# A change to a kernel

A Trainium2 kernel in raw Bass. Each change is traced through the code before it is run; then its result is given, and at the end why.

## The inputs

From the reference program:

~~~python
D_MODEL = 1024
BATCH = 1
SEQ = 256
DEPTH = 2
CHUNK = 64
D_MIX = D_MODEL
HEAD_DIM = 64
LRU_WIDTH = D_MIX // 4
LRU_BLOCKS = 4
LRU_BLOCK_W = LRU_WIDTH // LRU_BLOCKS
LRU_CONV = 4
LRU_C = 8.0
SWA_HEADS = (D_MIX // 4) // HEAD_DIM
SWA_KV_HEADS = 2
SWA_GROUP = SWA_HEADS // SWA_KV_HEADS
SWA_WINDOW = 128
SWA_WIN_CHUNKS = SWA_WINDOW // CHUNK
DIFF_HEADS = (D_MIX // 2) // (2 * HEAD_DIM)
DIFF_VDIM = 2 * HEAD_DIM
Q_BLOCK = 128
REL_BUCKETS = 32
REL_MAX_DIST = 128
N_BIAS_HEADS = SWA_HEADS + DIFF_HEADS
D_FF = 2816
EPS = 1e-6
NEG_INF = -1e30
IN_SPLITS = (
    LRU_WIDTH,
    LRU_WIDTH,
    SWA_HEADS * HEAD_DIM,
    SWA_KV_HEADS * HEAD_DIM,
    SWA_KV_HEADS * HEAD_DIM,
    DIFF_HEADS * 2 * HEAD_DIM,
    DIFF_HEADS * 2 * HEAD_DIM,
    DIFF_HEADS * DIFF_VDIM,
)
D_IN = sum(IN_SPLITS)
IN_OFFSETS = tuple(int(v) for v in np.cumsum(IN_SPLITS)[:-1])
kernel_name = 'hybrid_parallel_heads_streaming_encoder'
~~~

The reference program's inputs, by name, type and shape:

~~~text
x: float32 [1, 256, 1024]
rel_bias: float32 [32, 8]
ffn1_norm_pre: float32 [2, 1024]
ffn1_norm_post: float32 [2, 1024]
ffn1_w_gate: float32 [2, 1024, 2816]
ffn1_w_up: float32 [2, 1024, 2816]
ffn1_w_down: float32 [2, 2816, 1024]
mix_norm_pre: float32 [2, 1024]
mix_norm_post: float32 [2, 1024]
w_in: float32 [2, 1024, 2560]
w_out: float32 [2, 1024, 1024]
lru_conv_w: float32 [2, 4, 256]
lru_conv_b: float32 [2, 256]
lru_w_a: float32 [2, 4, 64, 64]
lru_b_a: float32 [2, 256]
lru_w_x: float32 [2, 4, 64, 64]
lru_b_x: float32 [2, 256]
lru_lambda: float32 [2, 256]
swa_sinks: float32 [2, 4]
diff_lambda_q1: float32 [2, 64]
diff_lambda_k1: float32 [2, 64]
diff_lambda_q2: float32 [2, 64]
diff_lambda_k2: float32 [2, 64]
diff_head_gain: float32 [2, 4, 128]
ffn2_norm_pre: float32 [2, 1024]
ffn2_norm_post: float32 [2, 1024]
ffn2_w_gate: float32 [2, 1024, 2816]
ffn2_w_up: float32 [2, 1024, 2816]
ffn2_w_down: float32 [2, 2816, 1024]
~~~

## The kernel

This version passes the check below. Parts that the changes do not touch are left out, as marked.

~~~python
import math
from contextlib import ExitStack
import numpy as np
import concourse.bass as bass
from concourse import mybir
F32 = mybir.dt.float32
F32R = mybir.dt.float32r
I32 = mybir.dt.int32
ALU = mybir.AluOpType
ACT = mybir.ActivationFunctionType
AX = mybir.AxisListType.X
P = 128
L, S, D, FF = 2, 256, 1024, 2816
NT = S // P
KT = D // P
PAIRS = FF // (2 * P)
UC = 2 * P
HD = 64
HALF = D // 2
EPS = 1e-6
SCALE = HD ** -0.5
NEG = -1e30
RING = 5
LAG = 2
FFN_ORDER = []
# ... lines 26 to 29 left out
TAIL = tuple(range(PAIRS - 1 - LAG, PAIRS))
FFN_ORDER += [("down", pair_) for pair_ in TAIL]
FFN_UNITS = len(FFN_ORDER)
assert FFN_UNITS == 3 * PAIRS
LRU_X, LRU_G, SWQ, SWKV, DQ, DK, DV = "lru_x", "lru_g", "swq", "swkv", "dq", "dk", "dv"
COLUMN = {LRU_X: 0, LRU_G: 256, SWQ: 512, SWKV: 768, DQ: 1024, DK: 1536, DV: 2048}
IN_ORDER = ((DV, 0), (DV, 1), (LRU_X, 0), (DQ, 0), (DK, 0), (DQ, 1), (DK, 1), (SWQ, 0), (SWKV, 0), (LRU_G, 0))
IN_UNITS = len(IN_ORDER)
U_LRU_X, U_DQ0, U_DK0, U_DQ1, U_DK1, U_SWQ, U_SWKV, U_LRU_G = range(2, 10)
OUT_KT = (4, 6, 0, 2)
OUT_A, OUT_B, OUT_LRU, OUT_SWA = range(4)
OUT_UNITS = len(OUT_KT)
MIX_UNITS = IN_UNITS + OUT_UNITS
LAYER_UNITS = 2 * FFN_UNITS + MIX_UNITS
ALL_UNITS = L * LAYER_UNITS
STAGES = 3 * L
JOBS = 3
JOB_A, JOB_B, JOB_SWA = 0, 1, 2
JOB_KT = (4, 6, 2)
SHIFTS = 384
PC_CONV = 0
PC_CB, PC_BA, PC_BX, PC_LAM = 8, 10, 12, 14
PC_N = 16
N_PARAMS = 4 + 2 + 4 + 4 + 2
GELU_C = math.sqrt(2.0 / math.pi)
POST, PRE = 0, 1
def stage_unit(s, n):
    l, part = divmod(s, 3)
    return l * LAYER_UNITS + (0, FFN_UNITS, FFN_UNITS + MIX_UNITS)[part] + n
def ffn_unit(s, kind, pair):
    return stage_unit(s, FFN_ORDER.index((kind, pair)))
def last_unit(s):
    return stage_unit(s, (MIX_UNITS if s % 3 == 1 else FFN_UNITS) - 1)
def ffn_number(s):
    return 2 * (s // 3) + (1 if s % 3 == 2 else 0)
def pair_number(s, i):
    return ffn_number(s) * (PAIRS - 1) + i - 1
def hid_number(s, i):
    return ffn_number(s) * PAIRS + i
def tile_number(l, u, t):
    return 2 * (l * (IN_UNITS - U_LRU_X) + u - U_LRU_X) + t
def lambda_start(l):
    return 0.8 - 0.6 * math.exp(-0.3 * l)
def quarter(s, t, h):
    return 4 * s + 2 * t + h
def root_number(s, t, kind):
    if s == 0:
        return t
    return 4 * s - 2 + (t if s == STAGES else 2 * t + kind)
class Chain:
    def __init__(self, eng, sem):
        self.eng, self.sem, self.n = eng, sem, 0
    def link(self, ins):
        self.n += 1
        ins.then_inc(self.sem, 1)
        self.eng.wait_ge(self.sem, self.n)
def program(nc, a, consts, out):
    ctx = ExitStack()
    with ctx:
        def sb(name, shape, dt=F32):
            return ctx.enter_context(nc.sbuf_tensor(name, shape, dt))
        def sem(name):
            return ctx.enter_context(nc.semaphore(name))
        ring_base = (nc.sbuf_base + 31) // 32 * 32
        raw = sb("raw", [P, RING, 2048])
        wlo = nc.alloc_sbuf_tensor_at("wlo", [P, RING, 2048], F32R, offset=ring_base)
        whi = sb("whi", [P, RING, 2048], F32R)
        xT = sb("xT", [P, KT, 2, S], F32R)
        yT = sb("yT", [P, KT, 2, S], F32R)
# ... lines 99 to 133 left out
        rs = sb("rs", [P, 2, 2])
        rw = sb("rw", [P, 2, 2])
        epsb = sb("epsb", [P, 1])
        nw = sb("nw", [P, 4, 4])
        sm = sb("sm", [P, 16, 8])
        UP = ctx.enter_context(nc.psum_tensor("UP", [P, 2048], F32))
        Y = ctx.enter_context(nc.psum_tensor("Y", [P, 2048], F32))
        shifts = nc.dram_tensor("shift_rows", [8, SHIFTS], F32, kind="Internal").ap()
        scratch = nc.dram_tensor("shift_scratch", [8, P, SHIFTS], F32, kind="Internal").ap()
        x_loaded = [[sem(f"x_loaded{t}{h}") for h in range(2)] for t in range(NT)]
        ones_set, gain_loaded, gain_spread = sem("ones_set"), sem("gain_loaded"), sem("gain_spread")
        consts_loaded, ident_loaded = sem("consts_loaded"), sem("ident_loaded")
        vec_done, vec_copied, vec_stored, vec_spread, shifted_loaded = (
            sem(n) for n in ("vec_done", "vec_copied", "vec_stored", "vec_spread", "shifted_loaded"))
        bias_ready = sem("bias_ready")
        raw_loaded = [sem(f"raw_loaded{i}") for i in range(RING)]
        first_loaded, first_hi, first_lo = sem("first_loaded"), sem("first_hi"), sem("first_lo")
        hi_ready, lo_ready, unit_used = sem("hi_ready"), sem("lo_ready"), sem("unit_used")
        pre_loaded, post_loaded, params_loaded = sem("pre_loaded"), sem("post_loaded"), sem("params_loaded")
        y_banks, y_squared, y_weighed = sem("y_banks"), sem("y_squared"), sem("y_weighed")
        x_half, x_squared = sem("x_half"), sem("x_squared")
        root_base, root_ready = sem("root_base"), sem("root_ready")
        xs_ready, xs_turned, xT_hi, xT_lo = sem("xs_ready"), sem("xs_turned"), sem("xT_hi"), sem("xT_lo")
        tok_first, tok_tanh, tok_hid, tok_turned = (sem(n) for n in ("tok_first", "tok_tanh", "tok_hid", "tok_turned"))
        gate_low, up_low = sem("gate_low"), sem("up_low")
        gate_sum, up_sum = sem("gate_sum"), sem("up_sum")
        gate_tanh, swished = sem("gate_tanh"), sem("swished")
        hid_ready, hid_hi, hid_lo = sem("hid_ready"), sem("hid_hi"), sem("hid_lo")
        first_tile, tile_copied, values_copied = (sem(n) for n in ("first_tile", "tile_copied", "values_copied"))
        keys_turned, keys_copied = sem("keys_turned"), sem("keys_copied")
        scores_done, logits_ready = sem("scores_done"), sem("logits_ready")
        exp_done, weights_ready = sem("exp_done"), sem("weights_ready")
        turned, turned_copied = sem("turned"), sem("turned_copied")
        att_done, att_squared, att_ready = sem("att_done"), sem("att_squared"), sem("att_ready")
        attT_done, mix_hi, mix_lo = sem("attT_done"), sem("mix_hi"), sem("mix_lo")
        sp_abs, sp_exp, sp_ready = sem("sp_abs"), sem("sp_exp"), sem("sp_ready")
        conv_ready, gates_done, gates_tanh = sem("conv_ready"), sem("gates_done"), sem("gates_tanh")
# ... lines 171 to 175 left out
        def cols(k, w):
            return w[:, k % RING, :].rearrange("p (k n) -> p k n", k=KT)
        def rows(k, w):
            return w[:, k % RING, :].rearrange("p (k n) -> p k n", k=2)
        def bank(ps, b, lo=0, hi=512):
            return ps[:, 512 * b + lo:512 * b + hi]
        def feature_half(h):
            return slice(HALF * h, HALF * h + HALF)
        def hidden(i):
            r = i % 4
            return yT[:, 2 * r:2 * r + 2, :, :]
        def wait_y_bank(eng, s, b):
            if b < 2 * NT - 1:
                eng.wait_ge(y_banks, s * (2 * NT - 1) + b + 1)
            else:
                eng.wait_ge(unit_used, last_unit(s) + 1)
        def wait_tile_copied(eng, l, u, t):
            eng.wait_ge(tile_copied, tile_number(l, u, t) + 1)
        ones = hid[0:1, 0, 0:P]
        FIRST_GAIN = bank(UP, 2), bank(UP, 3)
# ... lines 196 to 199 left out
        def maps_hi(t):
            return t[:, 0:1024].rearrange("p (m s) -> p m s", m=4)
        def maps_lo(t):
            return t[:, 1024:1536].rearrange("p (m s) -> p m s", m=4)
        SCORE_BANKS = (bank(Y, 0), bank(Y, 1), bank(Y, 2), bank(Y, 3))
        TURN_HI = (bank(UP, 2), bank(UP, 2), UP[:, 0:1024])
        TURN_LO = (bank(UP, 3), bank(UP, 3), bank(UP, 2))
        VALUES = (bank(UP, 2), bank(UP, 2), bank(UP, 0))
        OUT_TURNED = (bank(UP, 3), bank(UP, 3), bank(UP, 3))
        GATES = (bank(UP, 2), bank(UP, 3))
        KEYS = bank(Y, 0)
        @block.sync
        def _(sp):
            def row(t, l):
                return t[l:l + 1, :].rearrange("a n -> (a n)").partition_broadcast(P)
            def load(k, dst, src):
                if k >= RING:
                    sp.wait_ge(unit_used, k - RING + 1)
                sp.dma_start(dst, src).then_inc(raw_loaded[k % RING], 16)
            def load_cols(k, w, l, col):
                load(k, cols(k, raw), w[l].rearrange("(k p) n -> p k n", p=P)[:, :, col:col + UC])
            def load_rows(k, w, l, kt):
                load(k, rows(k, raw), w[l, kt * P:(kt + 2) * P, :].rearrange("(k p) n -> p k n", p=P))
            def load_pre(s):
                if s:
                    sp.wait_ge(xs_ready, quarter(s - 1, 1, 1) + 1)
                l, part = divmod(s, 3)
                sp.dma_start(gains[:, 0, :], row(a[("ffn1_norm_pre", "mix_norm_pre", "ffn2_norm_pre")[part]], l)).then_inc(pre_loaded, 16)
            def load_post(s):
                if s:
                    sp.wait_ge(y_weighed, 4 * s)
                l, part = divmod(s, 3)
                sp.dma_start(gains[:, 1, :], row(a[("ffn1_norm_post", "mix_norm_post", "ffn2_norm_post")[part]], l)).then_inc(post_loaded, 16)
# ... lines 233 to 246 left out
            def mixer(s):
                l = s // 3
                for u, (kind, part) in enumerate(IN_ORDER):
                    load_cols(stage_unit(s, u), a["w_in"], l, COLUMN[kind] + UC * part)
                    if u == 7:
                        load_post(s)
                    if u == 8:
                        load_pre(s + 1)
                for n, kt in enumerate(OUT_KT):
                    load_rows(stage_unit(s, IN_UNITS + n), a["w_out"], l, kt)
            def load_x(t):
                for h in range(2):
                    sp.dma_start(x[:, t, feature_half(h)], a["x"][0, t * P:(t + 1) * P, feature_half(h)]).then_inc(x_loaded[t][h], 16)
# ... lines 260 to 262 left out
            for h in range(2):
                sp.dma_start(cols(0, raw)[:, 4 * h:4 * h + 4, :],
                             a["ffn1_w_gate"][0, HALF * h:HALF * h + HALF, 0:UC].rearrange("(k p) n -> p k n", p=P)).then_inc(raw_loaded[0] if h else first_loaded, 16)
            load_x(1)
            load_cols(1, a["ffn1_w_up"], 0, 0)
            for s in range(STAGES):
                if s % 3 == 1:
                    mixer(s)
                else:
                    ffn(s, 2 if s == 0 else 0)
            for t in range(NT):
                for h in range(2):
                    sp.wait_ge(x_half, quarter(STAGES - 1, t, h) + 1)
                    sp.dma_start(out[0, t * P:(t + 1) * P, feature_half(h)], x[:, t, feature_half(h)]).then_inc(out_done, 16)
            sp.wait_ge(out_done, 16 * 2 * NT)
        @block.gpsimd
        def _(pool):
            G = nc.gpsimd
            def row(t, l):
                return t[l:l + 1, :].rearrange("a n -> (a n)").partition_broadcast(P)
            def small_parameters(l):
                if l:
                    pool.wait_ge(x_half, quarter(3 * l - 2, 1, 1) + 1)
                pool.wait_ge(pad_zero, 1)
                for i, name in enumerate(("lru_conv_b", "lru_b_a", "lru_b_x", "lru_lambda")):
                    pool.dma_start(par[:, PC_CB + 2 * i:PC_CB + 2 * i + 2].unsqueeze(2),
                                   a[name].rearrange("l (t p) -> l p t", p=P)[l:l + 1].rearrange("a p t -> p t a"),
                                   allow_slow_non_contiguous=True).then_inc(params_loaded, 16)
                for t in range(2):
                    pool.dma_start(par[:, PC_CONV + 4 * t:PC_CONV + 4 * t + 4].unsqueeze(2),
                                   a["lru_conv_w"][l:l + 1, :, t * P:(t + 1) * P].rearrange("a j p -> p j a"),
                                   allow_slow_non_contiguous=True).then_inc(params_loaded, 16)
                for i, name in enumerate(("lru_w_a", "lru_w_x")):
                    for h in range(2):
                        pool.dma_start(lruw[HD * h:HD * h + HD, :, i, HD * h:HD * h + HD],
                                       a[name].rearrange("l (t h) k j -> l h k t j", h=2)[l, h]).then_inc(params_loaded, 16)
                for i, name in enumerate(("diff_lambda_q1", "diff_lambda_q2", "diff_lambda_k1", "diff_lambda_k2")):
                    pool.dma_start(lamv[:, HD * i:HD * i + HD], row(a[name], l)).then_inc(params_loaded, 16)
                pool.dma_start(sink[:, :], row(a["swa_sinks"], l)).then_inc(params_loaded, 16)
                pool.dma_start(hgain[:, :], row(a["diff_head_gain"].rearrange("l h e -> l (h e)"), l)).then_inc(params_loaded, 16)
            pool.dma_start(onehot[:, :], consts["onehot"][:, :]).then_inc(consts_loaded, 16)
            pool.dma_start(table[:, :], a["rel_bias"][:, :]).then_inc(consts_loaded, 16)
            pool.wait_ge(vec_copied, 1)
            pool.dma_start(shifts[:, :], vec[:, :]).then_inc(vec_stored, 16)
            pool.wait_ge(hi_ready, 8)
            small_parameters(0)
            pool.wait_ge(hi_ready, 12)
            pool.wait_ge(vec_stored, 16)
            pool.dma_start(scratch[:, :, :], shifts[:, :].unsqueeze(1).to_broadcast([8, P, SHIFTS])).then_inc(vec_spread, 16)
            pool.wait_ge(vec_spread, 16)
            pool.dma_start(bias[:, :, :], bass.AP(scratch.tensor, P - 1, [[SHIFTS - 1, P], [P * SHIFTS, 8], [1, S]]))\
                .then_inc(shifted_loaded, 16)
            pool.wait_ge(shifted_loaded, 16)
            nc.gpsimd.memset(bias[0:HD, :, P + HD:S], NEG)
            nc.gpsimd.memset(bias[0:HD, 0:4, 0:HD], NEG)
            nc.gpsimd.memset(bias[HD:P, 0:4, 0:P], NEG).then_inc(bias_ready, 1)
            for l in range(1, L):
                pool.wait_ge(hi_ready, stage_unit(3 * l - 1, 14))
                small_parameters(l)
        @block.tensor
        def _(pe):
            def unit_ready(k):
                pe.wait_ge(hi_ready, k + 1)
                pe.wait_ge(lo_ready, k + 1)
            def keep_clock(n):
                for _ in range(n):
                    nc.tensor.matmul(bank(Y, 1, 0, P), ident[:, :], ident[:, :], start=True, stop=True)
            def feature_unit(b, k):
                h, o = cols(k, whi), cols(k, wlo)
                pe.wait_ge(hi_ready, k + 1)
                for c in range(2):
                    for kt in range(KT):
                        nc.tensor.matmul(bank(UP, b + c), h[:, kt, c * P:c * P + P], xT[:, kt, :, :].rearrange("p h s -> p (h s)"),
                                         start=kt == 0, stop=False, skip_group_check=True)
                pe.wait_ge(lo_ready, k + 1)
                for c in range(2):
                    for kt in range(KT):
# ... lines 340 to 342 left out
            def token_rows(k, parts, t, b, first, last):
                h, o = rows(k, whi), rows(k, wlo)
                for n, (act_hi, act_lo) in enumerate(parts):
                    for stat, mov, start, stop in ((act_hi, h, first and n == 0, False), (act_hi, o, False, False),
                                                   (act_lo, h, False, last and n == len(parts) - 1)):
                        mm = nc.tensor.matmul(bank(Y, 2 * t + b), stat[:, t * P:(t + 1) * P],
                                              mov[:, n, 512 * b:512 * b + 512], start=start, stop=stop)
                return mm
            def both_banks(k, parts, t, first=False, steps=range(6)):
                h, o = rows(k, whi), rows(k, wlo)
                for step in steps:
                    n, product = divmod(step, 3)
                    act_hi, act_lo = parts[n]
                    stat, mov = ((act_hi, h), (act_hi, o), (act_lo, h))[product]
                    for b in range(2):
                        mm = nc.tensor.matmul(bank(Y, 2 * t + b), stat[:, t * P:(t + 1) * P],
                                              mov[:, n, 512 * b:512 * b + 512], start=first and step == 0, stop=False)
                return mm
            def turn(s, t, h):
                pe.wait_ge(xs_ready, quarter(s, t, h) + 1)
                for kt in range(4 * h, 4 * h + 4):
                    tr = nc.tensor.transpose(UP[:, 1024 * t + P * kt:1024 * t + P * kt + P],
                                             xs[:, t, kt * P:(kt + 1) * P], ident[:, :])
                tr.then_inc(xs_turned, 1)
            def token_pair(s, t, first_signal):
                k = stage_unit(s, 0)
                assert k % RING + 1 < RING
                tok, dst = slice(t * P, t * P + P), bank(Y, 2 * t).rearrange("p (u n) -> p u n", u=2)
                def both(w, kt):
                    return w[:, k % RING:k % RING + 2, UC * kt:UC * kt + UC]
                if t == 0:
                    pe.wait_ge(hi_ready, k + 2)
                    pe.wait_ge(lo_ready, k + 2)
                for half in range(2):
                    part = range(4 * half, 4 * half + 4)
                    pe.wait_ge(xT_hi, quarter(s, t, half) + 1)
                    for kt in part:
                        nc.tensor.matmul(dst, xT[:, kt, 0, tok], both(whi, kt), start=kt == 0, stop=False)
                    for kt in part:
                        nc.tensor.matmul(dst, xT[:, kt, 0, tok], both(wlo, kt), start=False, stop=False)
                for kt in range(KT):
                    if kt % 4 == 0:
                        pe.wait_ge(xT_lo, quarter(s, t, kt // 4) + 1)
                    mm = nc.tensor.matmul(dst, xT[:, kt, 1, tok], both(whi, kt), start=False, stop=kt == KT - 1)
                mm.then_inc(unit_used if t else first_signal, 2)
            def first_unit(t):
                dst, tok = bank(Y, 2 * t, 0, UC), slice(t * P, t * P + P)
                h, o = cols(0, whi), cols(0, wlo)
                for half in range(2):
                    part = range(4 * half, 4 * half + 4)
                    pe.wait_ge(hi_ready if half else first_hi, 1)
                    pe.wait_ge(xT_hi, quarter(0, t, half) + 1)
                    for kt in part:
# ... lines 396 to 403 left out
            def second_unit(t):
                dst, tok = bank(Y, 2 * t, UC, 2 * UC), slice(t * P, t * P + P)
                h, o = cols(1, whi), cols(1, wlo)
                pe.wait_ge(hi_ready, 2)
                for part in range(2):
                    for kt in range(KT):
                        nc.tensor.matmul(dst, xT[:, kt, part, tok], h[:, kt, :], start=kt == part == 0, stop=False)
                pe.wait_ge(lo_ready, 2)
                for kt in range(KT):
                    mm = nc.tensor.matmul(dst, xT[:, kt, 0, tok], o[:, kt, :], start=False, stop=kt == KT - 1)
                mm.then_inc(unit_used if t else tok_first, 1)
# ... lines 415 to 431 left out
            def enter(s, first_signal):
                turn(s, 0, 1)
                token_pair(s, 0, first_signal)
                for h in range(2):
                    turn(s, 1, h)
                token_pair(s, 1, first_signal)
            def ffn(s):
                f = ffn_number(s)
                def hidden_parts(i):
                    return [(hidden(i)[:, n, 0, :], hidden(i)[:, n, 1, :]) for n in range(2)]
                def hidden_ready(i):
                    pe.wait_ge(hid_lo, hid_number(s, i) + 1)
                def gate_unit(i):
                    k = ffn_unit(s, "gate", i)
                    if i > 1:
                        pe.wait_ge(gate_sum, pair_number(s, i - 1) + 1)
                    feature_unit(0, k)
                def up_unit(i):
                    k = ffn_unit(s, "up", i)
                    if i > 1:
                        pe.wait_ge(up_sum, pair_number(s, i - 1) + 1)
                    feature_unit(2, k)
                def turn_first_pair():
                    for t in range(NT):
                        pe.wait_ge(tok_hid, 2 * f + t + 1)
                        for c in range(2):
                            tr = nc.tensor.transpose(bank(Y, 0, S * c + P * t, S * c + P * t + P),
                                                     hid[:, t, c * P:(c + 1) * P], ident[:, :])
                    tr.then_inc(tok_turned, 1)
# ... lines 461 to 502 left out
                def operands(r, part):
                    if j == JOB_SWA:
                        return swq[:, r, :], swk[:, r, :]
                    head = r + (2 if j == JOB_B else 0)
                    return dqk[:, head, :], dqk[:, 4 + head, :]
# ... lines 508 to 519 left out
            def turn_keys(l):
                wait_tile_copied(pe, l, U_SWKV, 1)
                pe.wait_ge(logits_ready, 2 * (l * JOBS + JOB_B) + 2)
                for t in range(NT):
                    for h in range(2):
                        tr = nc.tensor.transpose(KEYS[:, S * h + P * t:S * h + P * t + P], kdup[:, t, P * h:P * h + P], ident[:, :])
                tr.then_inc(keys_turned, 1)
            def turn_weights(l, j):
                pe.wait_ge(weights_ready, l * JOBS + j + 1)
                n = 4 if j == JOB_SWA else 2
                for m in range(n):
                    for s in range(2):
                        nc.tensor.transpose(TURN_HI[j][:, P * (2 * m + s):P * (2 * m + s) + P],
                                            maps_hi(prob)[:, 4 - n + m, s * P:(s + 1) * P], ident[:, :])
                for m in range(n):
                    tr = nc.tensor.transpose(TURN_LO[j][:, P * m:P * m + P], maps_lo(prob)[:, 4 - n + m, :], ident[:, :])
                tr.then_inc(turned, 1)
# ... lines 537 to 554 left out
            def turn_output(l, j):
                pe.wait_ge(att_ready, l * JOBS + j + 1)
                for t in range(NT):
                    for f in range(2):
                        tr = nc.tensor.transpose(OUT_TURNED[j][:, (2 * f + t) * P:(2 * f + t) * P + P], att[:, 2 * t + f, :],
                                                 ident[:, :])
                tr.then_inc(attT_done, 1)
            def lru_gates(l):
                pe.wait_ge(conv_ready, l + 1)
                for g in range(2):
                    for t in range(2):
                        mm = nc.tensor.matmul(GATES[g][:, S * t:S * t + S], lruw[:, t, g, :], lru_conv[:, t, :],
                                              start=True, stop=True)
                mm.then_inc(gates_done, 1)
# ... lines 569 to 587 left out
                def out_unit(n):
                    return stage_unit(s, IN_UNITS + n)
                def mixed(n):
                    kt = OUT_KT[n]
                    return [(yT[:, kt + i, 0, :], yT[:, kt + i, 1, :]) for i in range(2)]
                def out_ready(n, order):
                    unit_ready(out_unit(n))
                    pe.wait_ge(mix_lo, l * OUT_UNITS + order)
# ... lines 596 to 657 left out
        def _(act):
            A = nc.scalar
            def split(k):
                if k >= ALL_UNITS:
                    return
                act.wait_ge(raw_loaded[k % RING], (k // RING + 1) * 16)
                if k >= RING:
                    act.wait_ge(unit_used, k - RING + 1)
                A.activation(whi[:, k % RING, :], raw[:, k % RING, :], ACT.Copy).then_inc(hi_ready, 1)
            def split_first(h):
                act.wait_ge(raw_loaded[0] if h else first_loaded, 16)
                part = slice(1024 * h, 1024 * h + 1024)
                A.activation(whi[:, 0, part], raw[:, 0, part], ACT.Copy).then_inc(hi_ready if h else first_hi, 1)
            def square_y(s, t, b):
                wait_y_bank(act, s - 1, 2 * t + b)
                A.activation(junk[:, feature_half(b)], bank(Y, 2 * t + b), ACT.Square,
                             accum_out=ss[:, t, POST, b:b + 1]).then_inc(y_squared, 1)
            def square_x(s, t, h):
                if s:
                    act.wait_ge(x_half, quarter(s - 1, t, h) + 1)
                else:
                    act.wait_ge(x_loaded[t][h], 16)
                A.activation(junk[:, feature_half(h)], x[:, t, feature_half(h)], ACT.Square,
                             accum_out=ss[:, t, PRE, h:h + 1]).then_inc(x_squared, 1)
            def norm_root(s, t, kind):
                factor = 1.0 if kind == PRE or (s - 1) % 3 == 1 else 0.5
                if kind == POST:
                    act.wait_ge(y_squared, quarter(s - 1, t, 1) + 1)
                else:
                    act.wait_ge(x_squared, quarter(s, t, 1) + 1)
                act.wait_ge(root_base, root_number(s, t, kind) + 1)
                A.activation(root[:, t, kind:kind + 1], ss[:, t, kind, 1:2], ACT.Sqrt, scale=1.0 / (D * factor * factor),
                             bias=base_sum[:, t, kind:kind + 1]).then_inc(root_ready, 1)
            def turned_hi(s, t, h):
                act.wait_ge(xs_turned, quarter(s, t, h) + 1)
                A.activation(xT[:, 4 * h:4 * h + 4, 0, t * P:t * P + P],
                             bank(UP, 2 * t + h).rearrange("p (k s) -> p k s", k=4), ACT.Copy).then_inc(xT_hi, 1)
            def load_root_table():
                act.wait_ge(eps_set, 1)
                A.activation(nw[:, 3, 3:4], epsb[:, :], ACT.Sqrt)
            def enter_first():
                for t in range(NT):
                    for h in range(2):
                        square_x(0, t, h)
                    norm_root(0, t, PRE)
                    if t == 0:
                        split_first(0)
                        turned_hi(0, 0, 0)
                        turned_hi(0, 0, 1)
                        split_first(1)
                split(1)
                for h in range(2):
                    turned_hi(0, 1, h)
            def enter(s):
                for t in range(NT):
                    square_y(s, t, 0)
                    if t:
                        turned_hi(s, 0, 0)
                    square_y(s, t, 1)
                    norm_root(s, t, POST)
                    if t:
                        turned_hi(s, 0, 1)
                    for h in range(2):
                        square_x(s, t, h)
                    norm_root(s, t, PRE)
                for h in range(2):
                    turned_hi(s, 1, h)
            def ffn(s):
                f = ffn_number(s)
                def hidden_hi(i):
                    act.wait_ge(hid_ready, pair_number(s, i) + 1)
                    if i >= 4:
                        act.wait_ge(unit_used, ffn_unit(s, "down", i - 4) + 1)
                    A.activation(hidden(i)[:, :, 0, :], hid[:, :, :], ACT.Copy).then_inc(hid_hi, 1)
                def token_tanh(t):
                    if t == 0:
                        act.wait_ge(tok_first, 2 * f + 2)
                    else:
                        act.wait_ge(unit_used, ffn_unit(s, "up", 0) + 1)
                    A.activation(tanh[:, t, :], bank(Y, 2 * t, 0, UC), ACT.Tanh, scale=0.5).then_inc(tok_tanh, 1)
                def first_hidden_hi():
                    act.wait_ge(tok_turned, f + 1)
                    A.activation(hidden(0)[:, :, 0, :], bank(Y, 0).rearrange("p (c s) -> p c s", c=2), ACT.Copy).then_inc(hid_hi, 1)
                def gate_parts(i, lead):
                    act.wait_ge(unit_used, ffn_unit(s, "gate", i) + 1)
                    A.activation(gate_small[:, :, :], UP[:, 0:1024].rearrange("p (f c) -> p f c", f=2)[:, :, S:2 * S],
                                 ACT.Copy).then_inc(gate_low, 1)
                    lead()
                    act.wait_ge(gate_sum, pair_number(s, i) + 1)
                    if i == 1:
                        act.wait_ge(tok_hid, 2 * f + 2)
                    A.activation(tanh[:, :, :], gate[:, :, :], ACT.Tanh, scale=0.5).then_inc(gate_tanh, 1)
                def up_parts(i):
                    act.wait_ge(unit_used, ffn_unit(s, "up", i) + 1)
                    A.activation(up_small[:, :, :], UP[:, 1024:2048].rearrange("p (f c) -> p f c", f=2)[:, :, S:2 * S],
                                 ACT.Copy).then_inc(up_low, 1)
                split(stage_unit(s, 2))
                token_tanh(0)
                split(stage_unit(s, 3))
                token_tanh(1)
                split(stage_unit(s, 4))
                split(stage_unit(s, 5))
                for i in range(1, PAIRS):
                    gate_parts(i, lambda: split(ffn_unit(s, "gate", i) + 4))
                    if i == 1:
                        first_hidden_hi()
                    up_parts(i)
                    split(ffn_unit(s, "up", i) + 4)
                    hidden_hi(i)
                    if LAG <= i < PAIRS - 1:
                        split(ffn_unit(s, "down", i - LAG) + 4)
                    if s % 3 == 0 and i == 3:
                        small_parameters(s // 3)
                load_root_table()
                split(last_unit(s) + 2)
            def mixer(s):
                l = s // 3
                def values_copy(t):
                    if t == 0:
                        act.wait_ge(first_tile, l * IN_UNITS + 2)
                    else:
                        act.wait_ge(unit_used, stage_unit(s, 1) + 1)
                    A.activation(dv[:, t, :], bank(Y, 2 * t), ACT.Copy).then_inc(values_copied, 1)
                def tile(u, t):
                    if t:
                        act.wait_ge(unit_used, stage_unit(s, u) + 1)
                    else:
                        act.wait_ge(first_tile, l * IN_UNITS + u + 1)
                    src = bank(UP, t, 0, S)
                    if u == U_SWKV:
                        keys = src[:, 0:P].rearrange("p (h d) -> p h d", h=2).unsqueeze(2).to_broadcast([P, 2, 2, HD])
                        A.activation(kdup[:, t, :].rearrange("p (h c d) -> p h c d", h=2, c=2), keys, ACT.Copy)
                        ins = A.activation(swv[:, t, :], src[:, P:2 * P], ACT.Copy)
# ... lines 791 to 796 left out
                def keys_copy():
                    act.wait_ge(keys_turned, l + 1)
                    A.activation(swk[:, :, :], KEYS.rearrange("p (h s) -> p h s", h=2), ACT.Copy).then_inc(keys_copied, 1)
# ... lines 800 to 812 left out
                def copy_turned(j):
                    act.wait_ge(turned, l * JOBS + j + 1)
                    if j == JOB_B:
                        act.wait_ge(att_done, l * JOBS + JOB_A + 1)
                    n, probT, lo_at = (4, logit, 1024) if j == JOB_SWA else (2, turned_diff, 512)
                    A.activation(probT[:, 0:2 * n * P], TURN_HI[j][:, 0:2 * n * P], ACT.Copy)
                    A.activation(probT[:, lo_at:lo_at + n * P], TURN_LO[j][:, 0:n * P], ACT.Copy).then_inc(turned_copied, 1)
                def square_output(j):
                    act.wait_ge(att_done, l * JOBS + j + 1)
                    A.activation(junk[:, 0:512], VALUES[j], ACT.Square).then_inc(att_squared, 1)
                def output_hi(j):
                    act.wait_ge(attT_done, l * JOBS + j + 1)
                    kt = JOB_KT[j]
                    A.activation(yT[:, kt:kt + 2, 0, :], OUT_TURNED[j].rearrange("p (f s) -> p f s", f=2), ACT.Copy).then_inc(mix_hi, 1)
                def gate_tanhs():
                    act.wait_ge(gates_done, l + 1)
                    act.wait_ge(sp_ready, l + 1)
                    for g in range(2):
                        for t in range(2):
                            th = A.activation(lru_tanh[:, g, t, :], GATES[g][:, S * t:S * t + S], ACT.Tanh,
                                              scale=0.5, bias=sm[:, 14, 2 * g + t:2 * g + t + 1])
                    th.then_inc(gates_tanh, 1)
                def decays():
                    act.wait_ge(gates_tanh, l + 1)
                    for t in range(2):
                        A.activation(lru_decay[:, t, :], lru_tanh[:, 0, t, :], ACT.Tanh,
                                     scale=sm[:, 13, t:t + 1], bias=sm[:, 13, t:t + 1])
                        th = A.activation(lru_a[:, t, :], lru_tanh[:, 0, t, :], ACT.Exp,
                                          scale=sm[:, 13, 2 + t:3 + t], bias=sm[:, 13, 2 + t:3 + t])
                    th.then_inc(decay_tanh, 1)
                def decay_root():
                    act.wait_ge(decay_tanh, l + 1)
                    A.activation(lru_sqrt[:, :, :], lru_decay[:, :, :], ACT.Sqrt, scale=-1.0).then_inc(decay_sqrt, 1)
                def sp(n):
                    split(stage_unit(s, n))
                sp(2)
                values_copy(0)
# ... lines 850 to 881 left out
                copy_turned(JOB_B)
                sp(12)
                def behind_first_level():
                    tile(U_LRU_G, 1)
                    square_output(JOB_B)
                exps(JOB_SWA, behind_first_level)
                wait_tile_copied(act, l, U_LRU_G, 1)
                A.activation(lru_gsq[:, :, :], lg[:, :, :], ACT.Square, scale=math.sqrt(0.044715)).then_inc(g_squared, 1)
                sp(13)
                output_hi(JOB_B)
                act.wait_ge(g_cubed, l + 1)
                A.activation(lru_gtanh[:, :, :], lru_gsq[:, :, :], ACT.Tanh, scale=GELU_C).then_inc(g_tanh, 1)
                copy_turned(JOB_SWA)
                act.wait_ge(lru_ready, l + 1)
                A.activation(yT[:, 0:2, 0, :], lru_out[:, :, :], ACT.Copy).then_inc(mix_hi, 1)
                sp(14)
                load_root_table()
                output_hi(JOB_SWA)
                sp(15)
            def small_parameters(l):
                act.wait_ge(sp_abs, l + 1)
                A.activation(sm[:, 8, 0:2], sm[:, 7, 0:2], ACT.Exp, scale=-1.0)
                A.activation(sm[:, 0, 4:6], sm[:, 0, 0:2], ACT.Exp).then_inc(sp_exp, 1)
            load_root_table()
            enter_first()
            for s in range(STAGES):
                if s:
                    enter(s)
                if s % 3 == 1:
                    mixer(s)
                else:
                    ffn(s)
            for t in range(NT):
                for b in range(2):
                    square_y(STAGES, t, b)
                norm_root(STAGES, t, POST)
        @block.vector
        def _(dve):
            chain = Chain(dve, dve_order)
            link = chain.link
            V = nc.vector
            def split(k):
                if k >= ALL_UNITS:
                    return
                dve.wait_ge(hi_ready, k + 1)
                V.tensor_tensor(wlo[:, k % RING, :], raw[:, k % RING, :], whi[:, k % RING, :].bitcast(F32),
                                ALU.subtract).then_inc(lo_ready, 1)
            def split_half(k, h):
                if k >= ALL_UNITS:
                    return
                dve.wait_ge(hi_ready, k + 1)
                part = slice(1024 * h, 1024 * h + 1024)
                ins = V.tensor_tensor(wlo[:, k % RING, part], raw[:, k % RING, part], whi[:, k % RING, part].bitcast(F32), ALU.subtract)
                if h:
                    ins.then_inc(lo_ready, 1)
            def split_first(h):
                dve.wait_ge(hi_ready if h else first_hi, 1)
                part = slice(1024 * h, 1024 * h + 1024)
                V.tensor_tensor(wlo[:, 0, part], raw[:, 0, part], whi[:, 0, part].bitcast(F32), ALU.subtract).then_inc(lo_ready if h else first_lo, 1)
            def rsqrt4(y, sums, scale, eps):
                v, half, w, t = (nw[:, i, 0:4] for i in range(4))
                def times_squared(factor):
                    link(V.tensor_tensor(w, y, y, ALU.mult))
                    link(V.tensor_tensor(w, w, factor, ALU.mult))
# ... lines 946 to 954 left out
            def norm_base(s, t, kind):
                factor = 1.0 if kind == PRE or (s - 1) % 3 == 1 else 0.5
                scale, eps = 1.0 / (D * factor * factor), EPS / (factor * factor)
                if kind == POST:
                    dve.wait_ge(y_squared, quarter(s - 1, t, 0) + 1)
                else:
                    dve.wait_ge(x_squared, quarter(s, t, 0) + 1)
                V.tensor_scalar(base_sum[:, t, kind:kind + 1], ss[:, t, kind, 0:1], scale, eps, ALU.mult, ALU.add).then_inc(root_base, 1)
                link(V.tensor_scalar(half_sum[:, t, kind, 0:1], ss[:, t, kind, 0:1], -0.5 * scale, -0.5 * eps, ALU.mult, ALU.add))
# ... lines 964 to 975 left out
            def weigh_y(s, t, b):
                dve.wait_ge(post_loaded, 16 * s)
                dve.wait_ge(y_squared, quarter(s - 1, t, b) + 1)
                V.tensor_tensor(xs[:, t, feature_half(b)], bank(Y, 2 * t + b), gains[:, 1, feature_half(b)], ALU.mult).then_inc(y_weighed, 1)
            def add_y(s, t, h):
                dve.wait_ge(y_weighed, quarter(s - 1, t, h) + 1)
                part = x[:, t, feature_half(h)]
                V.scalar_tensor_tensor(part, xs[:, t, feature_half(h)], rs[:, t, POST:POST + 1], part, ALU.mult, ALU.add).then_inc(x_half, 1)
            def weigh_x(s, t, h):
                if s:
                    dve.wait_ge(pre_loaded, 16 * s)
                    dve.wait_ge(x_half, quarter(s - 1, t, h) + 1)
                    gain = gains[:, 0, feature_half(h)]
                else:
                    dve.wait_ge(gain_spread, h + 1)
                    gain = FIRST_GAIN[h]
                V.scalar_tensor_tensor(xs[:, t, feature_half(h)], x[:, t, feature_half(h)], rs[:, t, PRE:PRE + 1],
                                       gain, ALU.mult, ALU.mult).then_inc(xs_ready, 1)
            def turned_lo(s, t, h):
                dve.wait_ge(xT_hi, quarter(s, t, h) + 1)
                tok = slice(t * P, t * P + P)
                V.tensor_tensor(xT[:, 4 * h:4 * h + 4, 1, tok], bank(UP, 2 * t + h).rearrange("p (k s) -> p k s", k=4),
                                xT[:, 4 * h:4 * h + 4, 0, tok].bitcast(F32), ALU.subtract).then_inc(xT_lo, 1)
            def post(s, t, between=lambda: None):
                weigh_y(s, t, 0)
                norm_base(s, t, POST)
                between()
                weigh_y(s, t, 1)
                norm_scale(s, t, POST)
                for h in range(2):
                    add_y(s, t, h)
            def pre(s, t):
                norm_base(s, t, PRE)
                norm_scale(s, t, PRE)
                for h in range(2):
                    weigh_x(s, t, h)
            def enter_first():
                pre(0, 0)
                split_first(0)
                turned_lo(0, 0, 0)
                split_first(1)
                turned_lo(0, 0, 1)
                pre(0, 1)
                turned_lo(0, 1, 0)
                turned_lo(0, 1, 1)
                split(1)
                dve.wait_ge(vec_done, 1)
                V.tensor_scalar(vec[:, :], UP[0:8, 0:SHIFTS], 1.0 / SCALE, None, ALU.mult).then_inc(vec_copied, 1)
            def enter(s):
                split_half(stage_unit(s, 1), 0)
                post(s, 0)
                pre(s, 0)
                split_half(stage_unit(s, 1), 1)
                post(s, 1, lambda: turned_lo(s, 0, 0))
                turned_lo(s, 0, 1)
                pre(s, 1)
                turned_lo(s, 1, 0)
                turned_lo(s, 1, 1)
            def ffn(s):
                f = ffn_number(s)
                def token_hidden(t):
                    dve.wait_ge(tok_tanh, 2 * f + t + 1)
                    link(V.scalar_tensor_tensor(gate[:, t, :], tanh[:, t, :], 1.0, bank(Y, 2 * t, 0, UC), ALU.add, ALU.mult))
                    V.scalar_tensor_tensor(hid[:, t, :], gate[:, t, :], 0.5, bank(Y, 2 * t, UC, 2 * UC), ALU.mult, ALU.mult).then_inc(tok_hid, 1)
                def first_hidden_lo():
                    dve.wait_ge(hid_hi, hid_number(s, 0) + 1)
                    V.tensor_tensor(hidden(0)[:, :, 1, :], bank(Y, 0).rearrange("p (c s) -> p c s", c=2),
                                    hidden(0)[:, :, 0, :].bitcast(F32), ALU.subtract).then_inc(hid_lo, 1)
                def hidden_lo(i):
                    dve.wait_ge(hid_hi, hid_number(s, i) + 1)
                    V.tensor_tensor(hidden(i)[:, :, 1, :], hid[:, :, :], hidden(i)[:, :, 0, :].bitcast(F32), ALU.subtract).then_inc(hid_lo, 1)
                def gate_parts(i, lead):
                    dve.wait_ge(gate_low, pair_number(s, i) + 1)
                    if i > 1:
                        dve.wait_ge(hid_ready, pair_number(s, i - 1) + 1)
                    else:
                        dve.wait_ge(tok_hid, 2 * f + 2)
                    V.tensor_tensor(gate[:, :, :], UP[:, 0:1024].rearrange("p (f c) -> p f c", f=2)[:, :, 0:S],
                                    gate_small[:, :, :], ALU.add).then_inc(gate_sum, 1)
                    lead()
                    dve.wait_ge(gate_tanh, pair_number(s, i) + 1)
                    V.scalar_tensor_tensor(gate[:, :, :], tanh[:, :, :], 1.0, gate[:, :, :], ALU.add, ALU.mult).then_inc(swished, 1)
                def up_parts(i):
                    dve.wait_ge(up_low, pair_number(s, i) + 1)
                    V.tensor_tensor(up[:, :, :], UP[:, 1024:2048].rearrange("p (f c) -> p f c", f=2)[:, :, 0:S],
                                    up_small[:, :, :], ALU.add).then_inc(up_sum, 1)
                    dve.wait_ge(swished, pair_number(s, i) + 1)
                    dve.wait_ge(up_sum, pair_number(s, i) + 1)
                    if i == 1:
                        dve.wait_ge(tok_turned, f + 1)
                    V.scalar_tensor_tensor(hid[:, :, :], gate[:, :, :], 0.5, up[:, :, :], ALU.mult, ALU.mult).then_inc(hid_ready, 1)
                split(stage_unit(s, 2))
                token_hidden(0)
                split(stage_unit(s, 3))
                token_hidden(1)
                split(stage_unit(s, 4))
                split(stage_unit(s, 5))
                for i in range(1, PAIRS):
                    gate_parts(i, lambda: split(ffn_unit(s, "gate", i) + 4))
                    if i == 1:
                        first_hidden_lo()
                    up_parts(i)
                    if i < PAIRS - 1:
                        split(ffn_unit(s, "up", i) + 4)
                    hidden_lo(i)
                    if LAG <= i < PAIRS - 1:
                        split(ffn_unit(s, "down", i - LAG) + 4)
                    if s % 3 == 0 and i in (3, 4, 5):
                        small_parameters[i - 3](s // 3)
                split(last_unit(s) + 1)
            def lambda_dots(l):
                dve.wait_ge(params_loaded, (l + 1) * 16 * N_PARAMS)
                link(V.tensor_tensor(lamv[:, 0:2 * HD], lamv[:, 0:2 * HD], lamv[:, 2 * HD:4 * HD], ALU.mult))
                V.tensor_reduce(sm[:, 0, 0:2], lamv[:, 0:2 * HD].rearrange("p (i d) -> p i d", i=2), AX, ALU.add)
                V.tensor_scalar(sm[:, 14, 0:4], par[:, PC_BA:PC_BA + 4], 0.5, None, ALU.mult)
                in_maps = sink[:, :].rearrange("q (r p) -> q p r", p=2)
                for i, sign in enumerate((1.0, -1.0)):
                    for level in range(2):
                        V.tensor_scalar(sinks[:, i, 4 * level:4 * level + 4].rearrange("q (p r) -> q p r", p=2), in_maps, sign, None, ALU.mult)
                lam = par[:, PC_LAM:PC_LAM + 2]
                V.scalar_tensor_tensor(sm[:, 7, 0:2], lam, -1.0, lam, ALU.mult, ALU.max).then_inc(sp_abs, 1)
            def softplus_ratio(l):
                dve.wait_ge(sp_exp, l + 1)
                e, s, s2, q = sm[:, 8, 0:2], sm[:, 11, 0:2], sm[:, 11, 2:4], sm[:, 11, 4:6]
                link(V.tensor_scalar(s, e, 2.0, None, ALU.add))
                link(V.reciprocal(s, s))
                link(V.tensor_tensor(s, e, s, ALU.mult))
                link(V.tensor_tensor(s2, s, s, ALU.mult))
                link(V.tensor_scalar(q, s2, 1.0 / 15, None, ALU.mult))
                for n in (13, 11, 9):
                    link(V.scalar_tensor_tensor(q, q, 1.0 / n, s2, ALU.add, ALU.mult))
            def softplus(l):
                s, s2, q = sm[:, 11, 0:2], sm[:, 11, 2:4], sm[:, 11, 4:6]
                for n in (7, 5, 3):
                    link(V.scalar_tensor_tensor(q, q, 1.0 / n, s2, ALU.add, ALU.mult))
                link(V.scalar_tensor_tensor(q, q, 1.0, s, ALU.add, ALU.mult))
                link(V.tensor_scalar(s, par[:, PC_LAM:PC_LAM + 2], -1.0, 0.0, ALU.mult, ALU.max))
                link(V.scalar_tensor_tensor(q, q, 2.0, s, ALU.mult, ALU.add))
                V.tensor_scalar(sm[:, 13, 2:4], q, -4.0, None, ALU.mult)
                V.tensor_scalar(sm[:, 13, 0:2], q, -2.0, None, ALU.mult).then_inc(sp_ready, 1)
                link(V.tensor_tensor(sm[:, 1, 1:2], sm[:, 0, 5:6], sm[:, 0, 4:5], ALU.subtract))
                link(V.tensor_scalar(sm[:, 1, 0:1], sm[:, 1, 1:2], -lambda_start(l), None, ALU.add))
            small_parameters = lambda_dots, softplus_ratio, softplus
            def mixer(s):
                l = s // 3
                def sp(n):
                    split(stage_unit(s, n))
                def softmax_logits(j):
                    dve.wait_ge(scores_done, l * JOBS + j + 1)
                    if j == JOB_A:
                        dve.wait_ge(bias_ready, 1)
                    for level, (maps, keys) in enumerate(((maps_hi, S), (maps_lo, P))):
                        for m in range(4):
# ... lines 1129 to 1176 left out
                def output_lo(n, kt, src):
                    dve.wait_ge(mix_hi, l * OUT_UNITS + n)
                    V.tensor_tensor(yT[:, kt:kt + 2, 1, :], src, yT[:, kt:kt + 2, 0, :].bitcast(F32), ALU.subtract).then_inc(mix_lo, 1)
                def job_lo(j, n):
                    output_lo(n, JOB_KT[j], OUT_TURNED[j].rearrange("p (f s) -> p f s", f=2))
# ... lines 1182 to 1195 left out
                def recurrence_inputs():
                    dve.wait_ge(decay_tanh, l + 1)
                    dve.wait_ge(gates_done, l + 1)
                    link(V.scalar_tensor_tensor(lru_conv[:, :, :], lru_tanh[:, 1, :, :], 1.0, lru_conv[:, :, :], ALU.add, ALU.mult))
                    link(V.scalar_tensor_tensor(lru_conv[:, :, :], lru_a[:, :, :], 1.0, lru_conv[:, :, :], ALU.add, ALU.mult))
                def recurrence():
                    dve.wait_ge(decay_sqrt, l + 1)
                    link(V.tensor_tensor(lru_conv[:, :, :], lru_conv[:, :, :], lru_sqrt[:, :, :], ALU.mult))
                    for t in range(2):
                        ins = V.tensor_tensor_scan(lru_out[:, t, :], lru_a[:, t, :], lru_conv[:, t, :], 0.0, ALU.mult, ALU.add)
                    link(ins)
                def gelu_cube():
                    dve.wait_ge(g_squared, l + 1)
                    V.scalar_tensor_tensor(lru_gsq[:, :, :], lru_gsq[:, :, :], 1.0, lg[:, :, :], ALU.add, ALU.mult).then_inc(g_cubed, 1)
                def gelu_gate():
                    dve.wait_ge(g_tanh, l + 1)
                    link(V.scalar_tensor_tensor(lru_gtanh[:, :, :], lru_gtanh[:, :, :], 1.0, lg[:, :, :], ALU.add, ALU.mult))
                    V.scalar_tensor_tensor(lru_out[:, :, :], lru_out[:, :, :], 0.25, lru_gtanh[:, :, :], ALU.mult, ALU.mult).then_inc(lru_ready, 1)
# ... lines 1214 to 1259 left out
def shape_constants():
    rel = np.arange(SHIFTS) - (S - 1)
    side, exact = 16, 8
    n = np.abs(rel)
    far = exact + (np.log(np.maximum(n, 1).astype(np.float32) / np.float32(exact)) / np.float32(math.log(128 / exact))
                   * np.float32(side - exact)).astype(np.int32)
    bucket = np.where(rel > 0, side, 0) + np.where(n < exact, n, np.minimum(far, side - 1))
    return {
        "onehot": (np.arange(32)[:, None] == bucket[None, :]).astype(np.float32),
        "ident": np.eye(P, dtype=np.float32),
    }
NAMES = ["x", "rel_bias", "ffn1_norm_pre", "ffn1_norm_post", "ffn1_w_gate", "ffn1_w_up", "ffn1_w_down",
# ... lines 1272 to 1275 left out
def kernel(**inputs):
# ... lines 1277 to 1280 left out
    for name in NAMES:
        arr = np.ascontiguousarray(inputs[name])
        arrays[f"in_{name}"] = arr
        a[name] = nc.dram_tensor(f"in_{name}", arr.shape, mybir.dt.from_np(arr.dtype), kind="ExternalInput").ap()
    for name, arr in shape_constants().items():
        arrays[f"const_{name}"] = arr
        consts[name] = nc.dram_tensor(f"const_{name}", arr.shape, F32, kind="ExternalInput").ap()
    out = nc.dram_tensor("out_dram", (1, S, D), F32, kind="ExternalOutput").ap()
# ... lines 1289 to 1292 left out
~~~

## The check

Each version is built for the chip and then run in the instruction-level simulator with its race detector on. The run must end, and the outputs must be finite and agree with the reference within bounds. A version can fail by a data race, a semaphore race, a deadlock, NaN or inf, wrong values, a read of memory that it has not written, or a refusal by the build. The simulator fills memory that was never written with NaN and refuses most reads of bytes that still belong to an earlier tile.

## Change 1, to the kernel above

~~~diff
--- before.py
+++ after.py
@@ -149,6 +149,7 @@
         raw_loaded = [sem(f"raw_loaded{i}") for i in range(RING)]
         first_loaded, first_hi, first_lo = sem("first_loaded"), sem("first_hi"), sem("first_lo")
         hi_ready, lo_ready, unit_used = sem("hi_ready"), sem("lo_ready"), sem("unit_used")
+        second_half_lo = sem("second_half_lo")
         pre_loaded, post_loaded, params_loaded = sem("pre_loaded"), sem("post_loaded"), sem("params_loaded")
         y_banks, y_squared, y_weighed = sem("y_banks"), sem("y_squared"), sem("y_weighed")
         x_half, x_squared = sem("x_half"), sem("x_squared")
@@ -316,9 +317,18 @@
             nc.gpsimd.memset(bias[0:HD, :, P + HD:S], NEG)
             nc.gpsimd.memset(bias[0:HD, 0:4, 0:HD], NEG)
             nc.gpsimd.memset(bias[HD:P, 0:4, 0:P], NEG).then_inc(bias_ready, 1)
-            for l in range(1, L):
-                pool.wait_ge(hi_ready, stage_unit(3 * l - 1, 14))
-                small_parameters(l)
+            for s in range(1, STAGES):
+                if s % 3 == 0:
+                    pool.wait_ge(hi_ready, stage_unit(s - 1, 14))
+                    small_parameters(s // 3)
+                k = stage_unit(s, 1)
+                pool.wait_ge(bias_ready, 1)
+                if s > 1:
+                    pool.wait_ge(second_half_lo, s - 1)
+                pool.wait_ge(hi_ready, k + 1)
+                part = slice(0, 1024)
+                nc.gpsimd.tensor_tensor(wlo[:, k % RING, part], raw[:, k % RING, part], whi[:, k % RING, part].bitcast(F32),
+                                        ALU.subtract).then_inc(second_half_lo, 1)
         @block.tensor
         def _(pe):
             def unit_ready(k):
@@ -373,6 +383,7 @@
                 if t == 0:
                     pe.wait_ge(hi_ready, k + 2)
                     pe.wait_ge(lo_ready, k + 2)
+                    pe.wait_ge(second_half_lo, s)
                 for half in range(2):
                     part = range(4 * half, 4 * half + 4)
                     pe.wait_ge(xT_hi, quarter(s, t, half) + 1)
@@ -717,6 +728,8 @@
                     norm_root(s, t, POST)
                     if t:
                         turned_hi(s, 0, 1)
+                    else:
+                        split(stage_unit(s, 1))
                     for h in range(2):
                         square_x(s, t, h)
                     norm_root(s, t, PRE)
@@ -769,7 +782,6 @@
                     if s % 3 == 0 and i == 3:
                         small_parameters(s // 3)
                 load_root_table()
-                split(last_unit(s) + 2)
             def mixer(s):
                 l = s // 3
                 def values_copy(t):
@@ -897,7 +909,6 @@
                 sp(14)
                 load_root_table()
                 output_hi(JOB_SWA)
-                sp(15)
             def small_parameters(l):
                 act.wait_ge(sp_abs, l + 1)
                 A.activation(sm[:, 8, 0:2], sm[:, 7, 0:2], ACT.Exp, scale=-1.0)
@@ -1022,7 +1033,6 @@
                 dve.wait_ge(vec_done, 1)
                 V.tensor_scalar(vec[:, :], UP[0:8, 0:SHIFTS], 1.0 / SCALE, None, ALU.mult).then_inc(vec_copied, 1)
             def enter(s):
-                split_half(stage_unit(s, 1), 0)
                 post(s, 0)
                 pre(s, 0)
                 split_half(stage_unit(s, 1), 1)
~~~

### Trace

1. The diff, hunk by hunk.
 - New semaphore `second_half_lo`.
 - Pool: the loop over `l` becomes a loop over `s` 1..5. It keeps `small_parameters(1)` at s=3 and adds a subtract on columns 0:1024 of slot `stage_unit(s,1) % RING`, reading `raw` and `whi` and writing `wlo`.
 - PE `token_pair`: one more wait, `second_half_lo >= s`, at t=0.
 - ACT `enter`: `split(stage_unit(s, 1))` after the first POST root.
 - ACT `ffn`: `split(last_unit(s) + 2)` removed.
 - ACT `mixer`: `sp(15)` removed.
 - DVE `enter`: `split_half(stage_unit(s, 1), 0)` removed.

2. Is each unit still split once and in order on ACT? With PAIRS=11 and LAG=2, the FFN has 33 units, and the `TAIL` downs (8, 9, 10) are units 30, 31 and 32. So gate 10 is unit 28 and up 10 is unit 29. At i=10 ACT splits 28+4=32 and 29+4=33, and 33 is the next stage's unit 0. The removed call was unit 34, `stage_unit(1,1)`. It now runs in `enter(1)`, before `split(stage_unit(s,2))` or `sp(2)`. For the mixer, `sp(14)` is the next unit 0 and `sp(15)` the next unit 1, handled the same way. After stage 5 the removed call was `last_unit(5)+2 >= ALL_UNITS`, a no-op. Stage 0 keeps `split(1)` in `enter_first`. The `hi_ready` count is therefore still k+1 after unit k.

3. Does anything need `hi_ready` for unit 1 before ACT reaches its new place? DVE ends the FFN with `split(last_unit(s) + 1)`, which waits for 34 at stage 0; that value is reached at i=10. DVE `split_half(...,1)` waits for 35 after `pre(1,0)`. ACT's new split comes before `square_x(1,0,0)`, which `pre(1,0)` itself needs, so it is already issued. Pool's thresholds are 8 and 12, then 35 and onward. Nothing asks early.

4. Can ACT block in the new split? It needs `raw_loaded` for the slot and `unit_used >= 30` at k=34. Earlier it waited for the same values at an earlier point. Before the new split ACT needs `y_banks`, `root_base` and `y_squared`: DVE supplies `root_base` in `post(1,0)`, whose waits up to there are `post_loaded` and `y_squared`. The SP `ffn` body is left out and unchanged; the load of unit 34, in SP's `mixer`, had to be possible before `enter` already, because ACT used to wait for it there. No cycle.

5. Halves and aliasing. `wlo` is placed at `ring_base`, the address of `raw`, so the subtract is in place. Pool writes 0:1024 of the slot, and DVE h=1 writes 1024:2048; they are disjoint, and together they cover the slot. Does Pool overwrite `raw` while ACT still reads it for `whi`? Pool waits `hi_ready >= k+1`, attached to that ACT activation, so the read has finished. Pool reads and writes the same element address with the same dtype width, so no element is overwritten before it is read by another lane position.

6. Is the slot free of its previous user? The PE reads of `wlo` for unit k-5 end before `unit_used` reaches k-4, and the ACT split waits for that before it increments `hi_ready`. Pool inherits that order through `hi_ready`. The DMA write into `raw` likewise comes through `raw_loaded` to ACT and then to Pool.

7. Does the next load wait for Pool? SP loads unit k+5 after `unit_used >= k+1`. For stage units 0 and 1 that increment is the 2 given by `token_pair` at t=1. PE has by then passed `pe.wait_ge(second_half_lo, s)` at t=0, and matmuls complete in program order. Hence the Pool instruction has completed before the slot is refilled.

8. Does PE see both halves? Unit 1 of stages 1..5 is read by `both(wlo, kt)`, columns 256·kt: kt 0..3 is Pool's half, kt 4..7 DVE's. PE waits `lo_ready >= k+2` with k the unit 0 number, which is DVE's half of unit 1, and `second_half_lo >= s`. Pool makes the counter 1,2,3,4,5 for s=1..5, so every value matches. The name says second half while the data is the first half; the arithmetic is consistent.

9. Semaphore order. Only Pool increments `second_half_lo`, and it waits for s-1 before the next. At s=1 the earlier Pool instructions are `memset`s on `bias`, followed by `wait_ge(bias_ready, 1)`. The Trainium skill's GPSIMD reference warns that consecutive Pool instructions do not order the Q7 cores with each other. Here the subtract reads nothing that the memsets wrote, each partition stays on its own core, and waits stand between neighbours anyway.

10. Pool progress. Trip s=1 needs `hi_ready` 35. Trip s=2 needs `stage_unit(2,1)+1` = 33+14+1+1 = 49. At s=3 Pool waits `hi_ready` 61, then `x_half` 8 from `enter(2)`, issues the parameter DMAs, then waits 82 (`stage_unit(3,1)` = 81). ACT reaches 61 inside `ffn(2)`. DVE needs those parameters only in stage 3 at i=3, after the stage 3 entry, and the DMAs are issued before Pool's stage 3 subtract, so no circular wait arises. Before s=1, Pool's bias work needs only stage 0 events and DMA completions. The parameter DMAs keep the same guards as before.

11. Operand legality. Pool reads and writes SBUF only, fp32-width data over 128 partitions, with an elementwise subtract; the Trainium skill's GPSIMD page describes such two-input tensor work as slower but allowed. The output dtype is F32R, as on DVE. Whether the builder treats an F32R output from Pool differently the Trainium skill does not say, so a small doubt stays.

12. Waits lost with the removed blocks. DVE no longer waits for `hi_ready` of unit 1 before `weigh_y(s,0,0)`. That write to `xs` still follows `y_squared`, which follows `y_banks` from the PE tail. ACT loses the `unit_used` wait before `square_y`, but `wait_y_bank` is the wait that guards the bank it reads. The moved split uses `Copy` and touches neither `root` nor `ss`.

13. Weighing. The riskiest new access is Pool's in-place write of `wlo[:, k % RING, 0:1024]`. It is closed in front by `pool.wait_ge(hi_ready, k + 1)` and behind by `pe.wait_ge(second_half_lo, s)` ahead of the `unit_used` increment. Counts, halves and progress agree through all five trips. The forecast is a pass, with the remaining risk in left-out lines and in the Pool F32R output.

Verdict before the run: it passes the check (chance of passing: 88 in 100).

### Result

The version passed the check. It also gave the right result on a Trainium2 chip.

## Why change 1 passed

A near version failed with a data race:

~~~text
RaceCondition: Serialization hazard (Pool instruction with Q7 core 0 writing SBUF partitions 64-79 then Pool instruction with Q7 core 4 writing SBUF partitions 64-79): the earlier instruction is Pool instruction #28 and engine Pool is only synchronized with Pool instructions through #4 when the current instruction issues; two Q7 cores both reading, or both writing, the same 16 SBUF partitions at the same time can corrupt data and hang the Pool engine (seen on trn2 hardware). Make the Pool engine wait for the earlier instruction's completion before it issues the current one.
Earlier instruction:
[cut]
~~~

From that version to this one:

~~~diff
--- before.py
+++ after.py
@@ -323,4 +323,7 @@
                     small_parameters(s // 3)
                 k = stage_unit(s, 1)
+                pool.wait_ge(bias_ready, 1)
+                if s > 1:
+                    pool.wait_ge(second_half_lo, s - 1)
                 pool.wait_ge(hi_ready, k + 1)
                 part = slice(0, 1024)
~~~

The place most likely to break is Pool's own queue. The last `bias` memset, `bias[HD:P, 0:4, 0:P]`, starts at partition 64. The new subtract starts at partition 0. Q7 cores are counted from an operand's start partition, so core 0 writes partitions 64-79 in the memset and core 4 writes them in the subtract. The message states the rule: two cores both writing the same 16 partitions at once can corrupt data and hang the engine, so Pool must wait for the earlier instruction's completion. That the bytes are disjoint, `bias` against `wlo`, does not help.

`pool.wait_ge(bias_ready, 1)` is that wait, since `bias_ready` is incremented by this memset. The near version lacks it and has only `pool.wait_ge(hi_ready, k + 1)`, which ACT increments and which says nothing about Pool's completion. Its message names core 0, then core 4, on 64-79; the pair is likely this memset and the first subtract.

The other added wait, on `second_half_lo`, orders successive subtracts. They all start at partition 0, so each core keeps its 16 partitions. PE's `pe.wait_ge(second_half_lo, s)` covers the data side.

The trace in hindsight. Step 9 decided it, with the right line and half the reason. Its words "each partition stays on its own core" are false: partitions 64-79 belong to core 0 in the memset that starts at 64 and to core 4 in the subtract. What protects the pair is the wait on `bias_ready`, which the step quotes and then treats as a spare ("anyway"). It tested only data dependence between the two instructions. Step 13 consequently omits that wait from its closing lines. The recounted values 34, 35, 49, 61, 8 and 82 hold. Step 2's unit order rests partly on left-out lines of `FFN_ORDER`, and step 4 on the unseen SP `ffn`. The result settles step 11's doubt about an F32R output from Pool.

To carry over. When work is added to the Pool queue, compare the start partitions of Pool compute instructions, neighbouring or not, wherever Pool has not waited for the earlier instruction's completion.
